# A change to a kernel

A Trainium2 kernel in Tile. Each change is traced through the code before it is run; then its result is given, and at the end why.

## The inputs

From the reference program:

~~~python
D_MODEL = 1024
BATCH = 1
SEQ = 1024
DEPTH = 2
EPS = 1e-6
GRID_W = 64
D_MIX = D_MODEL
HEAD_DIM = 64
ATT_HEADS = (D_MIX // 2) // HEAD_DIM
ATT_KV_HEADS = 2
ATT_GROUP = ATT_HEADS // ATT_KV_HEADS
ATT_WIDTH = ATT_HEADS * HEAD_DIM
KV_WIDTH = ATT_KV_HEADS * HEAD_DIM
ATT_SCALE = HEAD_DIM ** -0.5
Q_BLOCK = 128
ROPE_THETA = 10000.0
ROPE_AXIS_DIM = HEAD_DIM // 2
HGRN_WIDTH = D_MIX // 4
HGRN_DK = 64
HGRN_DV = 64
HGRN_HEADS = HGRN_WIDTH // HGRN_DV
HGRN_CHUNK = 16
CONV_WIDTH = D_MIX - ATT_WIDTH - HGRN_WIDTH
CONV_KERNEL = 31
CONV_PAD = (CONV_KERNEL - 1) // 2
D_FF = 4 * D_MODEL
IN_COLS = ATT_WIDTH + 2 * KV_WIDTH + 5 * HGRN_WIDTH + 2 * CONV_WIDTH
kernel_name = "hybrid_parallel_heads_encoder"
_drawn_inputs = setup_inputs
def setup_inputs(seed: int = 0) -> dict:
    key = jax.random.key(seed)
    ks = jax.random.split(key, 16)
    n = lambda k, shape: jax.random.normal(k, shape, jnp.float32)
    return {
        "x": n(ks[0], (BATCH, SEQ, D_MODEL)),
        "w_in": n(ks[1], (DEPTH, D_MODEL, IN_COLS)) * D_MODEL ** -0.5,
        "w_out": n(ks[2], (DEPTH, D_MIX, D_MODEL)) * D_MIX ** -0.5,
        "norm_mix": 1.0 + 0.05 * n(ks[3], (DEPTH, D_MODEL)),
        "norm_mlp": 1.0 + 0.05 * n(ks[4], (DEPTH, D_MODEL)),
        "q_norm": 1.0 + 0.05 * n(ks[5], (DEPTH, HEAD_DIM)),
        "k_norm": 1.0 + 0.05 * n(ks[6], (DEPTH, HEAD_DIM)),
        "hgrn_lb_fwd": 0.5 * n(ks[7], (DEPTH, HGRN_WIDTH)),
        "hgrn_lb_bwd": 0.5 * n(ks[8], (DEPTH, HGRN_WIDTH)),
        "hgrn_norm": 1.0 + 0.05 * n(ks[9], (DEPTH, HGRN_WIDTH)),
        "conv_w": n(ks[10], (DEPTH, CONV_KERNEL, CONV_WIDTH)) * CONV_KERNEL ** -0.5,
        "conv_b": 0.02 * n(ks[11], (DEPTH, CONV_WIDTH)),
        "conv_ln_g": 1.0 + 0.05 * n(ks[12], (DEPTH, CONV_WIDTH)),
        "conv_ln_b": 0.02 * n(ks[13], (DEPTH, CONV_WIDTH)),
        "w_mlp_in": n(ks[14], (DEPTH, D_MODEL, D_FF)) * D_MODEL ** -0.5,
        "w_mlp_out": n(ks[15], (DEPTH, D_FF, D_MODEL)) * D_FF ** -0.5,
    }
def setup_inputs(seed=0):
    import zlib
    import numpy as np
    out = dict(_drawn_inputs(seed))
    spreads = {}
    factors = {'q_norm': 8.0, 'k_norm': 8.0, 'hgrn_norm': 2.9, 'conv_b': 3.613, 'conv_ln_b': 7.071}
    for name, (base, spread) in spreads.items():
        noise = np.random.default_rng([zlib.crc32(name.encode()), seed]).standard_normal(out[name].shape)
        drawn = base * np.exp(spread * noise) if base else spread * noise
        out[name] = __import__('jax').numpy.asarray(drawn.astype(out[name].dtype))
    for name, factor in factors.items():
        out[name] = (out[name] * factor).astype(out[name].dtype)
    return out
~~~

## The kernel

This version passes the check below. Parts that the changes do not touch are left out, as marked.

~~~python
from contextlib import ExitStack
import numpy as np
import concourse.bass as bass
import concourse.tile as tile
from concourse import mybir
from concourse._compat import with_exitstack
F32 = mybir.dt.float32
F32R = mybir.dt.float32r
I32 = mybir.dt.int32
U8 = mybir.dt.uint8
AF = mybir.ActivationFunctionType
ALU = mybir.AluOpType
AX = mybir.AxisListType
P = 128
L = 1024
DM = 1024
KT = DM // P
DFF = 4096
DEPTH = 2
ZT = 20
EPS = 1e-6
CK = 31
CPAD = 15
LEVELS = (2, 4, 8, 16, 32, 64)
NPAIR = DFF // P // 2 - 1
SG = 4
ZORDER = (16, 18, 17, 19, 6, 10, 12, 8, 14, 5, 4, 0, 1, 2, 3, 7, 11, 13, 9, 15)
PAR = {}
_n = 0
for _name, _w in (
# ... lines 31 to 35 left out
NPAR = _n
# ... lines 37 to 51 left out
):
    nc = tc.nc
    dbg = dbg or {}
    mark = dbg.get("mark") or (lambda s: None)
    cnt = [0]
    def nm(s):
        cnt[0] += 1
        return f"{s}_{cnt[0]}"
    class Pool:
        def __init__(self, name, side="left", space=None):
            self.st = ExitStack()
            kw = {} if space is None else {"space": space}
            if space is None:
                kw["side"] = side
            self.p = self.st.enter_context(tc.tile_pool(name=nm(name), bufs=1, **kw))
        def t(self, shape, tag, bufs=1, dt=F32):
            return self.p.tile(list(shape), dt, tag=tag, name=nm(tag), bufs=bufs)
        def close(self):
            self.st.close()
    dram = Pool("dram", space=bass.MemoryType.DRAM)
    psum = Pool("psum", space=bass.MemoryType.PSUM)
    cst = Pool("cst")
# ... lines 74 to 81 left out
    gd = dram.t([2, P, L], "gd")
    xmd = dram.t([KT, P, L], "xmd")
    ad = dram.t([DFF // P, P, L], "ad")
    def ps2():
        return psum.t([P, 2, 512], "S2", bufs=2)
    def psc():
        return psum.t([P, 512], "c", bufs=2)
    def pse():
        return psum.t([P, 512], "e", bufs=2)
    def tmp(shape=(P, L), dt=F32):
        return sp_.t(shape, "tmp", bufs=4, dt=dt)
    def x8(shape=(P, L), dt=F32):
        return sp_.t(shape, "x8", bufs=8, dt=dt)
    par = cst.t([P, DEPTH, NPAR], "par")
    nc.sync.dma_start(par, par_d)
    cons = cst.t([P, 260], "cons")
    nc.sync.dma_start(cons, const_d)
    masks = cst.t([P, len(LEVELS), P], "masks", dt=U8)
    ident = cons[:, 0:128]
    hsel = cons[:, 128:130]
    ones = cons[:, 130:131]
    mean_w = cons[:, 131:132]
    same_head = cons[:, 132:260]
    def pv(l, name, i=0, w=1):
        o, n = PAR[name]
        return par[:, l, o + i : o + i + w]
# ... lines 108 to 131 left out
        nc.vector.tensor_scalar(a, src, scale, EPS, op0=ALU.mult, op1=ALU.add)
        nc.vector.tensor_scalar(y.bitcast(I32), a.bitcast(I32), -0.5, 1597463007.0, op0=ALU.mult, op1=ALU.add)
        for _ in range(3):
# ... lines 135 to 157 left out
    wsrc, wready = [], []
    for l in range(DEPTH):
        wsrc += [(w_in[l, c], nc.vector) for c in ZORDER]
        wsrc += [(w_out[l, j], nc.gpsimd) for j in range(KT)]
        wsrc += [(w1[l, 2 * NPAIR + i], nc.vector) for i in range(2)]
    def wnext(ahead=2):
        while wsrc and len(wready) < ahead + 1:
            wready.append(wtile(*wsrc.pop(0)))
        return wready.pop(0)
    def wtile(src, eng):
        raw = wp.t([P, 1024], "raw", bufs=2)
        nc.sync.dma_start(raw, src)
        hi = wp.t([P, 1024], "whi", bufs=3, dt=F32R)
        lo = wp.t([P, 1024], "wlo", bufs=3, dt=F32R)
        nc.scalar.activation(hi, raw, AF.Copy)
        eng.tensor_tensor(lo, raw, hi.bitcast(F32), op=ALU.subtract)
        return hi, lo
    def split(x, hi, lo, g=None, eng=nc.vector):
        if g is None:
            nc.scalar.activation(hi, x, AF.Copy)
            eng.tensor_tensor(lo, x, hi.bitcast(F32), op=ALU.subtract)
        else:
            nc.scalar.activation(hi, x, AF.Copy, scale=g)
            nc.vector.scalar_tensor_tensor(lo, x, g, hi.bitcast(F32), op0=ALU.mult, op1=ALU.subtract)
    def dense(*a):
        drain(dense_steps(*a))
    def dense_steps(zp, whi, wlo, xs, order=range(KT)):
        order = list(order)
        for k in order:
            wh = whi[:, k * P : (k + 1) * P]
            wl = wlo[:, k * P : (k + 1) * P]
            xh, xl = xs[k]
            f, z = k == order[0], k == order[-1]
            for w, xx, first, last in ((wh, xh, f, False), (wh, xl, False, False), (wl, xh, False, z)):
                for h in range(2):
                    nc.tensor.matmul(
                        zp[:, h, :], w, xx[:, h * 512 : (h + 1) * 512], start=first, stop=last
                    )
            yield
    def norm_stats(ssq):
        sp = pse()
        tok_sums(sp, ssq, ones)
        rc = cst.t([P, 8], "Rc", bufs=2)
        nc.vector.tensor_copy(rc, rstd(sp[:, 0:8], 8, 1.0 / DM))
        w = widen(rc, 1)
        rb = sp_.t([P, L], "Rb")
        for h in range(2):
            nc.scalar.activation(rb[:, h * 512 : (h + 1) * 512], flip(w, h), AF.Copy)
        return rc, rb
    class Norm:
        def __init__(self, gain):
            self.xs, self.gain, self.order, self.sums = [None] * KT, gain, [], 0
            self.ssq = tmp()
        def add(self, k, x, sq=True):
            xh = xsp.t([P, L], "xs", bufs=16, dt=F32R)
            xl = xsp.t([P, L], "xs", bufs=16, dt=F32R)
            split(x, xh, xl, self.gain(k))
            self.xs[k] = (xh, xl)
            self.order.append(k)
            if sq:
                self.square(x)
        def square(self, x):
            if self.sums == 0:
                nc.scalar.activation(self.ssq, x, AF.Square)
            else:
                sq = tmp()
                nc.scalar.activation(sq, x, AF.Square)
                nc.gpsimd.tensor_tensor(self.ssq, self.ssq, sq, op=ALU.add)
            self.sums += 1
        def done(self):
            self.rc, self.rb = norm_stats(self.ssq)
            return self.xs, self.rc, self.rb
    def drain(gen):
        for _ in gen:
            pass
    xsp = Pool("xs")
    norm = Norm(lambda k: pv(0, "nmix", k))
    xk = [x8() for _ in range(KT)]
    for k in range(KT):
        if k < 2:
            wready.append(wtile(*wsrc.pop(0)))
        nc.sync.dma_start(xk[k], xin[k])
        norm.add(k, xk[k], sq=False)
    for k in range(KT):
        norm.square(xk[k])
    mraw = x8((P, len(LEVELS), P))
    nc.sync.dma_start(mraw, mask_d)
    nc.gpsimd.tensor_copy(masks, mraw)
    lower_bounds()
    for l in range(DEPTH):
        mark(f"z{l}")
        src_d = xin if l == 0 else xd
        xs, rc, rb = norm.done()
        hg = Pool("hg", side="right")
        zcols = list(ZORDER)
        def zsteps(col, then):
            assert zcols.pop(0) == col
            whi, wlo = wnext()
            zp = ps2()
            yield from dense_steps(zp, whi, wlo, xs, norm.order)
            then(zp.rearrange("p a b -> p (a b)"))
            yield
        def ztile(col):
            got = []
            drain(zsteps(col, got.append))
            return got[0]
        def evac(zp, dst):
            nc.vector.tensor_tensor(dst, zp, rb, op=ALU.mult)
        us = []
        def conv_in(i):
            a = tmp()
            yield from zsteps(16 + i, lambda zp: evac(zp, a))
            s = tmp()
            yield from zsteps(18 + i, lambda zp: evac(zp, s))
            nc.scalar.activation(s, s, AF.Sigmoid)
            u = x8()
            nc.gpsimd.tensor_tensor(u, a, s, op=ALU.mult)
            us.append(u)
# ... lines 276 to 293 left out
        def conv_all():
            yield from conv(0)
            yield from conv(1)
            conv_tail(ys)
            yield
# ... lines 299 to 330 left out
                nc.gpsimd.tensor_tensor(s, s, y, op=ALU.mult)
                nc.sync.dma_start(mixd[2 + i], s)
        class Hgrn:
            def __init__(self, ls, fill=iter(())):
                self.ls = ls
                def ztile(col):
                    got = []
                    for _ in zsteps(col, got.append):
                        next(fill, None)
                    return got[0]
                X = self.X = hg.t([P, 4, L], "X")
                T = self.T = hg.t([P, 2, L], "T")
                vt = self.vt = hg.t([P, 8, P], "vt")
                hq = self.hq = hg.t([P, L], "m4", bufs=5)
                evac(ztile(6 + ls), hq)
                for d, kslot, qslot in ((0, 0, 2), (1, 3, 1)):
                    zt = tmp()
                    evac(ztile(10 + 2 * d + ls), zt)
                    nc.scalar.activation(T[:, d], zt, AF.Sigmoid)
                    nc.scalar.activation(X[:, kslot], zt, AF.Sigmoid, scale=-1.0)
                    om = oml[:, l, d, ls : ls + 1]
                    nc.scalar.activation(T[:, d], T[:, d], AF.Identity, scale=om, bias=lbt[:, l, d, ls : ls + 1])
                    nc.scalar.activation(X[:, kslot], X[:, kslot], AF.Copy, scale=om)
                    nc.vector.tensor_tensor(X[:, qslot], hq, T[:, d], op=ALU.mult)
                hks = self.hks = hg.t([P, L], "m4", bufs=5)
                nc.vector.tensor_tensor(hks, X[:, 0], X[:, 3], op=ALU.add)
                iv = self.iv = hg.t([P, L], "m4", bufs=5)
                evac(ztile(8 + ls), iv)
                for h in range(2):
                    tpv = pse()
                    for q in range(4):
                        c = h * 4 + q
                        nc.tensor.transpose(tpv[:, q * P : (q + 1) * P], iv[:, c * P : (c + 1) * P], ident)
                    nc.scalar.activation(
                        vt[:, h * 4 : h * 4 + 4, :], tpv.rearrange("p (a b) -> p a b", a=4), AF.Copy
                    )
                gl = tmp()
                evac(ztile(14 + ls), gl)
                gate = tmp()
                nc.scalar.activation(gate, gl, AF.Sigmoid)
                nc.gpsimd.tensor_tensor(gate, gate, gl, op=ALU.mult)
                nc.gpsimd.tensor_scalar(gate, gate, pv(l, "hn", ls), 0.0, op0=ALU.mult, op1=ALU.add)
                nc.sync.dma_start(gd[ls], gate)
            def near(self):
                X, w0, iv = self.X, self.hks, self.iv
                nc.gpsimd.tensor_tensor(w0, w0, self.hq, op=ALU.mult)
# ... lines 377 to 401 left out
            def scores(self, lev):
                X = self.X
# ... lines 404 to 434 left out
            def core(self):
# ... lines 436 to 468 left out
                for d in range(2):
                    U = pse()
# ... lines 471 to 528 left out
        drain(conv_in(0))
        drain(conv_in(1))
        cg = conv_all()
        h0 = Hgrn(0)
        mark(f"qkv{l}")
        ropeC = x8()
        ropeS = x8()
# ... lines 536 to 544 left out
        VS = []
        def vpart(zp):
            v = tmp()
            evac(zp, v)
# ... lines 549 to 577 left out
        nc.vector.tensor_tensor(r2, rc, rc, op=ALU.mult)
# ... lines 579 to 603 left out
        for _ in h0.core():
# ... lines 605 to 608 left out
        drain(cg)
        mark(f"kprep{l}")
        KH, KL = [], []
        for g in range(2):
            kk = tmp()
            nc.sync.dma_start(kk[0:64], kd[64 * g : 64 * g + 64])
            nc.sync.dma_start(kk[64:128], kd[64 * g : 64 * g + 64])
# ... lines 616 to 622 left out
        def att_query(hf):
            h, half, _ = units[hf * 4]
            j, hh = h // 2, h % 2
            qq = tmp((P, 512))
            for r in range(2):
                nc.sync.dma_start(
                    qq[64 * r : 64 * r + 64], qd[j, 64 * hh : 64 * hh + 64, half * 512 : half * 512 + 512]
                )
            QS = tmp((P, 512), dt=F32R) if hf == 0 else ap_.t([P, 512], "QS", bufs=2, dt=F32R)
            nc.scalar.activation(QS, qq, AF.Copy)
            eng = nc.gpsimd if hf > 1 else nc.vector
            eng.tensor_tensor(QS[64:128], qq[64:128], QS[64:128].bitcast(F32), op=ALU.subtract)
            QSs[hf] = QS
        mark(f"hz1_{l}")
        h1 = Hgrn(1)
        att_query(0)
        gen = h1.core()
        xsp.close()
        mark(f"att{l}")
        ap_ = Pool("att")
        def att_scores(u):
            h, half, qt = units[u]
            j, hh, g = h // 2, h % 2, h // 4
            S = ps2()
            qs = QSs[u // 4][:, qt * P : (qt + 1) * P]
            for kk, first in ((KH[g], True), (KL[g], False)):
                for hb in range(2):
                    nc.tensor.matmul(
                        S[:, hb, :], qs, kk[:, hb * 512 : (hb + 1) * 512], start=first, stop=not first
                    )
            mx = cst.t([P, 4], "mx", bufs=4)
            ci = (half * 4 + qt) * 2 + hh
            Pt = ap_.t([P, 2, 512], "P", bufs=3)
            nc.vector.tensor_scalar(
                Pt, S, nqc[:, j, ci : ci + 1], 3.0e38, op0=ALU.mult, op1=ALU.min, accum_out=mx[:, 1:2]
            )
            nc.scalar.activation(Pt, Pt, AF.Exp, bias=mx[:, 1:2], scale=-1.0, accum_out=mx[:, 2:3])
            nc.vector.reciprocal(mx[:, 3:4], mx[:, 2:3])
            nc.gpsimd.tensor_scalar(Pt, Pt, mx[:, 3:4], 0.0, op0=ALU.mult, op1=ALU.add)
            Ps[u] = Pt
        def att_flip(u, hb):
            key = (u // 2, hb)
            if u % 2 == 0:
                PTs[key] = [ap_.t([P, 4, 256], "PT", bufs=12, dt=F32R) for _ in range(2)]
# ... lines 667 to 702 left out
        mixs = [None] * KT
        def mix_split(k, raw, pool, tag, bufs, eng=nc.vector):
            mh = pool.t([P, L], tag, bufs=bufs, dt=F32R)
            ml = pool.t([P, L], tag, bufs=bufs, dt=F32R)
            if f"mix{l}" in dbg:
                nc.sync.dma_start(dbg[f"mix{l}"][k], raw)
            split(raw, mh, ml, eng=eng)
            mixs[k] = (mh, ml)
        NU = len(units)
        att_scores(0)
        att_scores(1)
        mxp = None
        todo = [6, 7, 4, 5]
        for u in range(NU):
# ... lines 717 to 744 left out
        xsp = Pool("xs")
        for j in (2, 3):
            mix_split(j, mrs[j], xsp, "xs", 16, nc.vector)
        xT = []
        norm = Norm(lambda k: pv(l, "nmlp", k))
        for j in range(KT):
            xt = x8()
            nc.sync.dma_start(xt, src_d[j])
            xT.append(xt)
            whi, wlo = wnext()
            zp = ps2()
            dense(zp, whi, wlo, mixs, (6, 7, 4, 5, 0, 1, 2, 3))
            nc.vector.tensor_tensor(xt, xt, zp.rearrange("p a b -> p (a b)"), op=ALU.add)
            if f"xm{l}" in dbg:
                nc.sync.dma_start(dbg[f"xm{l}"][j], xT[j])
            nc.sync.dma_start(xmd[j], xt)
            norm.add(j, xt)
        mxp.close()
        mark(f"mlp{l}")
        mtp = Pool("mt", side="right")
        xs, rc, rb = norm.done()
        last_l = l == DEPTH - 1
        def m_t():
            return mtp.t([P, L], "m", bufs=14)
        def b_t():
            return xsp.t([P, L], "xs", bufs=16)
        def halves(t):
            return t[:, 0:512], t[:, 512:1024]
        def parts(src, box):
            hi, lo = halves(box.bitcast(F32R))
            nc.scalar.activation(hi, src, AF.Copy)
            nc.vector.tensor_tensor(lo, src, hi.bitcast(F32), op=ALU.subtract)
            return hi, lo
        def add(dst, a, b):
            nc.gpsimd.tensor_tensor(dst, a, b, op=ALU.add)
        def sub(dst, a, b):
            nc.gpsimd.tensor_tensor(dst, a, b, op=ALU.subtract)
        PASSES = ((0, 0), (0, 1), (1, 0))
        for i in range(2):
            f = 2 * NPAIR + i
            whi, wlo = wnext()
            zp = ps2()
            dense(zp, whi, wlo, xs, norm.order)
            r = tmp()
            nc.vector.scalar_tensor_tensor(
                r, zp.rearrange("p a b -> p (a b)"), 0.0, rb, op0=ALU.max, op1=ALU.mult
            )
            nc.scalar.activation(r, r, AF.Square)
            nc.sync.dma_start(ad[f], r)
        def unit(kh, n, kt):
            k = 4 * kh + kt
            sl = xT[k][:, n * 512 : (n + 1) * 512]
            nc.vector.scalar_tensor_tensor(
                sl, sl, pv(l, "nmlp", k), rb[:, n * 512 : (n + 1) * 512], op0=ALU.mult, op1=ALU.mult
            )
            return sl
        R4 = range(4)
        BC = {}
        B11 = [unit(0, 0, kt) for kt in R4]
        BC["M1"] = [parts(B11[kt], m_t()) for kt in R4]
        B21 = [unit(1, 0, kt) for kt in R4]
        BC["M2"] = [parts(B21[kt], m_t()) for kt in R4]
        B12, B22 = [], []
        for kt in R4:
            B12.append(unit(0, 1, kt))
            sub(B11[kt], B12[kt], B11[kt])
            B22.append(unit(1, 1, kt))
        BC["M3"] = [None] * 4
        BC["M6"] = []
        BC["M7"] = []
        t2s = [xsp.t([P, L], "xs", bufs=16) for _ in range(2)]
        T2 = [halves(t2s[kt // 2])[kt % 2] for kt in R4]
        for kt in R4:
            sub(T2[kt], B22[kt], B11[kt])
            BC["M6"].append(parts(T2[kt], m_t()))
        for kt in R4:
            sub(B21[kt], B21[kt], T2[kt])
        BC["M4"] = [parts(B21[kt], b_t()) for kt in R4]
        for kt in R4:
            sub(B12[kt], B22[kt], B12[kt])
        BC["M7"] = [parts(B12[kt], b_t()) for kt in R4]
        BC["M5"] = [parts(B11[kt], b_t()) for kt in R4]
        BC["M3"] = [parts(B22[kt], b_t()) for kt in R4]
        wflip = [0]
        def w_box():
            wflip[0] += 1
            return wp.t([P, 1024], "whi" if wflip[0] % 2 else "wlo", bufs=3)
        raws, S, WC = {}, {}, {}
        def load_pair(p):
            raws[p] = []
            for i in range(2):
                t = wp.t([P, 1024], "raw", bufs=2) if p % 2 == 0 else m_t()
                nc.sync.dma_start(t, w1[l, 2 * p + i])
                raws[p].append(t)
        def spare(p):
            return tmp() if p % 2 == 0 else x8()
        def w_parts(p, name):
            (a11, a12), (a21, a22) = halves(raws[p][0]), halves(raws[p][1])
            if name == "M1":
                WC[p, name] = parts(a11, w_box())
                S[p] = halves(spare(p))
                s1 = S[p][0]
                add(s1, a21, a22)
                sub(a21, a11, a21)
                sub(a11, s1, a11)
            elif name == "M2":
                WC[p, name] = parts(a12, w_box())
                sub(a12, a12, a11)
            else:
                src = {"M6": a11, "M4": a22, "M7": a21, "M5": S[p][0], "M3": a12}[name]
                WC[p, name] = parts(src, w_box())
        st = {}
        def product(p, name):
            d = st.setdefault(p, {})
            if name in ("M1", "M5"):
                d["P" if name == "M1" else "R"] = psc() if name == "M1" else pse()
            elif name == "M2":
                d["Q"], d["S"] = (lambda t: (t[:, 0, :], t[:, 1, :]))(ps2())
            bank = d[{"M1": "P", "M6": "P", "M7": "P", "M2": "Q", "M4": "S", "M5": "R", "M3": "R"}[name]]
            w = WC.pop((p, name))
            n = 0
            for kt in R4:
                for i, j in PASSES:
                    nc.tensor.matmul(
                        bank, w[i][:, kt * P : (kt + 1) * P], BC[name][kt][j],
                        start=n == 0 and name not in ("M6", "M7", "M3"), stop=n == 11,
                        skip_group_check=True,
                    )
                    n += 1
            def join(m, h, a, b):
                o = d["o"][m][:, h * 512 : (h + 1) * 512]
                nc.vector.tensor_tensor(o, a, b, op=ALU.add)
                nc.vector.scalar_tensor_tensor(o, o, 0.0, o, op0=ALU.max, op1=ALU.mult)
            if name == "M1":
                d["m1"], d["u2"] = halves(spare(p))
                nc.scalar.activation(d["m1"], bank, AF.Copy)
            elif name == "M2":
                d["o"] = [spare(p), spare(p)]
                join(0, 0, bank, d["m1"])
            elif name == "M6":
                nc.scalar.activation(d["u2"], bank, AF.Copy)
            elif name == "M7":
                u3 = d["u3"] = S[p][1]
                nc.scalar.activation(u3, bank, AF.Copy)
                join(1, 0, d["S"], u3)
            elif name == "M5":
                join(1, 1, bank, d["u3"])
                nc.sync.dma_start(ad[2 * p + 1], d["o"][1])
            elif name == "M3":
                join(0, 1, bank, d["u2"])
                nc.sync.dma_start(ad[2 * p], d["o"][0])
        seq = []
        for p in range(NPAIR):
            seq += [(p, n) for n in ("M1", "M2", "M6", "M4", "M7", "M5")]
            if p > 0:
                seq.insert(len(seq) - 5, (p - 1, "M3"))
        seq.append((NPAIR - 1, "M3"))
        AHEAD = 4
        nload, nsplit = 0, 0
        for k, (p, name) in enumerate(seq):
            while nload < NPAIR and nload <= p + 1:
                load_pair(nload)
                nload += 1
            while nsplit < len(seq) and nsplit <= k + AHEAD:
                w_parts(*seq[nsplit])
                nsplit += 1
            product(p, name)
        mark(f"mlq{l}")
        if not last_l:
            norm = Norm(lambda k: pv(l + 1, "nmix", k))
        xT = []
        for k in range(KT):
            xt = x8()
            nc.sync.dma_start(xt, xmd[k])
            xT.append(xt)
        WT, AT, ST, CB = {}, {}, {}, {}
        NAMES = ("M1", "M2", "M6", "M4", "M7", "M5", "M3")
        def load2(sg, i):
            for q in range(SG):
                f = 2 * (sg * SG + q) + i
                t = m_t()
                nc.sync.dma_start(t, w2[l, f])
                a = m_t() if i == 0 else b_t()
                nc.sync.dma_start(a, ad[f])
                WT[q, i], AT[q, i] = t, a
        def parts2(sg, name, q):
            if q == 0 and name in ("M1", "M2"):
                load2(sg, 0 if name == "M1" else 1)
            w0, a0 = (halves(t[q, 0]) for t in (WT, AT))
            a11, a21 = w0
            b11, b12 = a0
            if name == "M1":
                src = (a11, b11)
            else:
                a12, a22 = halves(WT[q, 1])
                b21, b22 = halves(AT[q, 1])
            if name == "M2":
                src = (a12, b21)
            elif name == "M6":
                s, t = ST[q] = halves(tmp())
                add(s, a21, a22)
                sub(a21, a11, a21)
                sub(a11, s, a11)
                sub(b11, b12, b11)
                sub(t, b22, b11)
                sub(b12, b22, b12)
                src = (a11, t)
            elif name == "M4":
                sub(b21, b21, ST[q][1])
                src = (a22, b21)
            elif name == "M3":
                sub(a12, a12, a11)
                src = (a12, b22)
            elif name == "M7":
                src = (a21, b12)
            elif name == "M5":
                src = (ST[q][0], b11)
            if q < 3:
                boxes = b_t(), b_t()
            else:
                boxes = wp.t([P, 1024], "whi", bufs=3), wp.t([P, 1024], "wlo", bufs=3)
            CB[sg, name, q] = [parts(x, box) for x, box in zip(src, boxes)]
        stages = [(sg, n) for sg in range(DFF // P // 2 // SG) for n in NAMES]
        bank = {}
        TARGET = {
            "M1": ((0, 0),), "M2": ((0, 0),), "M6": ((0, 1),), "M4": ((1, 0),), "M7": ((1, 0), (1, 1)),
            "M5": ((1, 1),), "M3": ((0, 1),),
        }
        for q in range(SG):
            parts2(*stages[0], q)
        for k, (sg, name) in enumerate(stages):
            final = sg == stages[-1][0]
            if name == "M1":
                two = [ps2(), ps2()]
                bank["P"] = [two[dt // 2][:, dt % 2, :] for dt in R4]
            elif name in ("M2", "M4", "M5"):
                bank["Q"] = [psc() if dt % 2 else pse() for dt in R4]
            banks = bank["P" if name in ("M1", "M6", "M7") else "Q"]
            for dt in R4:
                n = 0
                for q in range(SG):
                    w, a = CB[sg, name, q]
                    for i, j in PASSES:
# ... lines 988 to 994 left out
                    x = xT[4 * m + dt]
                    sl = x[:, h * 512 : (h + 1) * 512]
                    nc.vector.tensor_tensor(sl, sl, banks[dt], op=ALU.add)
                if k + 1 < len(stages):
                    parts2(*stages[k + 1], dt)
                if final and name in ("M5", "M3"):
                    j = dt + (4 if name == "M5" else 0)
                    if last_l:
                        nc.sync.dma_start(out[j], xT[j])
                    else:
# ... lines 1005 to 1017 left out
    w2 = c(f("w_mlp_out").reshape(DEPTH, DFF // P, P, DM))
    par = np.zeros((P, DEPTH, NPAR), np.float32)
# ... lines 1020 to 1022 left out
    tiles = lambda n, k: f(n).reshape(DEPTH, k, P).transpose(2, 0, 1)
    put("nmix", tiles("norm_mix", 8))
    put("nmlp", tiles("norm_mlp", 8))
# ... lines 1026 to 1029 left out
    put("hn", tiles("hgrn_norm", 2))
# ... lines 1031 to 1034 left out
    cons = np.zeros((P, 260), np.float32)
# ... lines 1036 to 1053 left out
    masks = np.zeros((P, len(LEVELS), P), np.float32)
    for n, s in enumerate(LEVELS):
        same = (i[:, None] // (2 * s)) == (i[None, :] // (2 * s))
# ... lines 1057 to 1062 left out
def kernel(**inputs):
# ... lines 1064 to 1067 left out
    args = [
        nc.dram_tensor(n, a.shape, mybir.dt.from_np(a.dtype), kind="ExternalInput").ap()
        for n, a in arrays.items()
    ]
    o = nc.dram_tensor("out_t", (KT, P, L), F32, kind="ExternalOutput").ap()
# ... lines 1073 to 1075 left out
    got = np.asarray(r.results[0]["out_t"]).reshape(DM, L)
    return np.ascontiguousarray(got.T).reshape(1, L, DM)
~~~

## The check

Each version is built for the chip and then run in the instruction-level simulator with its race detector on. The run must end, and the outputs must be finite and agree with the reference within bounds. A version can fail by a data race, a semaphore race, a deadlock, NaN or inf, wrong values, a read of memory that it has not written, or a refusal by the build. The simulator fills memory that was never written with NaN and refuses most reads of bytes that still belong to an earlier tile. Tile gives a tile its slot at its first write; tiles of one tag take their slots in the order in which the code first writes them, while other ready work may be reordered; a deadlock over slots is found when the kernel is built.

## Change 1, to the kernel above

~~~diff
--- before.py
+++ after.py
@@ -24,7 +24,7 @@
 LEVELS = (2, 4, 8, 16, 32, 64)
 NPAIR = DFF // P // 2 - 1
 SG = 4
-ZORDER = (16, 18, 17, 19, 6, 10, 12, 8, 14, 5, 4, 0, 1, 2, 3, 7, 11, 13, 9, 15)
+ZORDER = (16, 18, 17, 19, 6, 10, 12, 14, 8, 5, 4, 0, 1, 2, 3, 7, 11, 13, 15, 9)
 PAR = {}
 _n = 0
 for _name, _w in (
@@ -93,9 +93,7 @@
     def x8(shape=(P, L), dt=F32):
         return sp_.t(shape, "x8", bufs=8, dt=dt)
     par = cst.t([P, DEPTH, NPAR], "par")
-    nc.sync.dma_start(par, par_d)
     cons = cst.t([P, 260], "cons")
-    nc.sync.dma_start(cons, const_d)
     masks = cst.t([P, len(LEVELS), P], "masks", dt=U8)
     ident = cons[:, 0:128]
     hsel = cons[:, 128:130]
@@ -161,9 +159,11 @@
         wsrc += [(w_out[l, j], nc.gpsimd) for j in range(KT)]
         wsrc += [(w1[l, 2 * NPAIR + i], nc.vector) for i in range(2)]
     def wnext(ahead=2):
-        while wsrc and len(wready) < ahead + 1:
+        wahead(ahead + 1)
+        return wready.pop(0)
+    def wahead(n):
+        while wsrc and len(wready) < n:
             wready.append(wtile(*wsrc.pop(0)))
-        return wready.pop(0)
     def wtile(src, eng):
         raw = wp.t([P, 1024], "raw", bufs=2)
         nc.sync.dma_start(raw, src)
@@ -216,17 +216,19 @@
             self.order.append(k)
             if sq:
                 self.square(x)
-        def square(self, x):
+        def square(self, x, eng=nc.gpsimd):
             if self.sums == 0:
                 nc.scalar.activation(self.ssq, x, AF.Square)
             else:
                 sq = tmp()
                 nc.scalar.activation(sq, x, AF.Square)
-                nc.gpsimd.tensor_tensor(self.ssq, self.ssq, sq, op=ALU.add)
+                eng.tensor_tensor(self.ssq, self.ssq, sq, op=ALU.add)
             self.sums += 1
         def done(self):
             self.rc, self.rb = norm_stats(self.ssq)
-            return self.xs, self.rc, self.rb
+            return self.rc, self.rb
+    def halves(t):
+        return t[:, 0:512], t[:, 512:1024]
     def drain(gen):
         for _ in gen:
             pass
@@ -236,20 +238,22 @@
     for k in range(KT):
         if k < 2:
             wready.append(wtile(*wsrc.pop(0)))
+            nc.sync.dma_start(*((par, par_d) if k == 0 else (cons, const_d)))
         nc.sync.dma_start(xk[k], xin[k])
         norm.add(k, xk[k], sq=False)
     for k in range(KT):
-        norm.square(xk[k])
-    mraw = x8((P, len(LEVELS), P))
-    nc.sync.dma_start(mraw, mask_d)
-    nc.gpsimd.tensor_copy(masks, mraw)
+        norm.square(xk[k], nc.vector)
     lower_bounds()
     for l in range(DEPTH):
         mark(f"z{l}")
         src_d = xin if l == 0 else xd
-        xs, rc, rb = norm.done()
+        xs = norm.xs
         hg = Pool("hg", side="right")
         zcols = list(ZORDER)
+        def norm_now(got=[]):
+            if not got:
+                got.append(norm.done())
+            return got[0]
         def zsteps(col, then):
             assert zcols.pop(0) == col
             whi, wlo = wnext()
@@ -262,13 +266,17 @@
             drain(zsteps(col, got.append))
             return got[0]
         def evac(zp, dst):
-            nc.vector.tensor_tensor(dst, zp, rb, op=ALU.mult)
+            nc.vector.tensor_tensor(dst, zp, norm_now()[1], op=ALU.mult)
         us = []
         def conv_in(i):
-            a = tmp()
-            yield from zsteps(16 + i, lambda zp: evac(zp, a))
-            s = tmp()
-            yield from zsteps(18 + i, lambda zp: evac(zp, s))
+            a, s, got = tmp(), tmp(), []
+            yield from zsteps(16 + i, got.append)
+            for k, _ in enumerate(zsteps(18 + i, got.append)):
+                if k == (4 if l == 0 else 0):
+                    norm_now()
+                yield
+            evac(got[0], a)
+            evac(got[1], s)
             nc.scalar.activation(s, s, AF.Sigmoid)
             u = x8()
             nc.gpsimd.tensor_tensor(u, a, s, op=ALU.mult)
@@ -331,13 +339,8 @@
                 nc.gpsimd.tensor_tensor(s, s, y, op=ALU.mult)
                 nc.sync.dma_start(mixd[2 + i], s)
         class Hgrn:
-            def __init__(self, ls, fill=iter(())):
+            def __init__(self, ls, mid=lambda: None):
                 self.ls = ls
-                def ztile(col):
-                    got = []
-                    for _ in zsteps(col, got.append):
-                        next(fill, None)
-                    return got[0]
                 X = self.X = hg.t([P, 4, L], "X")
                 T = self.T = hg.t([P, 2, L], "T")
                 vt = self.vt = hg.t([P, 8, P], "vt")
@@ -354,6 +357,16 @@
                     nc.vector.tensor_tensor(X[:, qslot], hq, T[:, d], op=ALU.mult)
                 hks = self.hks = hg.t([P, L], "m4", bufs=5)
                 nc.vector.tensor_tensor(hks, X[:, 0], X[:, 3], op=ALU.add)
+                gl = tmp()
+                evac(ztile(14 + ls), gl)
+                gate = tmp()
+                nc.scalar.activation(gate, gl, AF.Sigmoid)
+                if ls == 1:
+                    nc.scalar.activation(cst.t([P, 4], "mx", bufs=4)[:, 0:1], gate[:, 0:1], AF.Exp)
+                nc.gpsimd.tensor_tensor(gate, gate, gl, op=ALU.mult)
+                nc.gpsimd.tensor_scalar(gate, gate, pv(l, "hn", ls), 0.0, op0=ALU.mult, op1=ALU.add)
+                nc.sync.dma_start(gd[ls], gate)
+                mid()
                 iv = self.iv = hg.t([P, L], "m4", bufs=5)
                 evac(ztile(8 + ls), iv)
                 for h in range(2):
@@ -364,13 +377,6 @@
                     nc.scalar.activation(
                         vt[:, h * 4 : h * 4 + 4, :], tpv.rearrange("p (a b) -> p a b", a=4), AF.Copy
                     )
-                gl = tmp()
-                evac(ztile(14 + ls), gl)
-                gate = tmp()
-                nc.scalar.activation(gate, gl, AF.Sigmoid)
-                nc.gpsimd.tensor_tensor(gate, gate, gl, op=ALU.mult)
-                nc.gpsimd.tensor_scalar(gate, gate, pv(l, "hn", ls), 0.0, op0=ALU.mult, op1=ALU.add)
-                nc.sync.dma_start(gd[ls], gate)
             def near(self):
                 X, w0, iv = self.X, self.hks, self.iv
                 nc.gpsimd.tensor_tensor(w0, w0, self.hq, op=ALU.mult)
@@ -529,6 +535,11 @@
         drain(conv_in(0))
         drain(conv_in(1))
         cg = conv_all()
+        rc, rb = norm_now()
+        if l == 0:
+            mraw = x8((P, len(LEVELS), P))
+            nc.sync.dma_start(mraw, mask_d)
+            nc.vector.tensor_copy(masks, mraw)
         h0 = Hgrn(0)
         mark(f"qkv{l}")
         ropeC = x8()
@@ -609,7 +620,7 @@
         drain(cg)
         mark(f"kprep{l}")
         KH, KL = [], []
-        for g in range(2):
+        def keys(g):
             kk = tmp()
             nc.sync.dma_start(kk[0:64], kd[64 * g : 64 * g + 64])
             nc.sync.dma_start(kk[64:128], kd[64 * g : 64 * g + 64])
@@ -623,23 +634,16 @@
         def att_query(hf):
             h, half, _ = units[hf * 4]
             j, hh = h // 2, h % 2
-            qq = tmp((P, 512))
+            qq, QS = halves(x8()) if hf == 0 else (tmp((P, 512)), None)
             for r in range(2):
                 nc.sync.dma_start(
                     qq[64 * r : 64 * r + 64], qd[j, 64 * hh : 64 * hh + 64, half * 512 : half * 512 + 512]
                 )
-            QS = tmp((P, 512), dt=F32R) if hf == 0 else ap_.t([P, 512], "QS", bufs=2, dt=F32R)
+            QS = ap_.t([P, 512], "QS", bufs=2, dt=F32R) if QS is None else QS.bitcast(F32R)
             nc.scalar.activation(QS, qq, AF.Copy)
             eng = nc.gpsimd if hf > 1 else nc.vector
             eng.tensor_tensor(QS[64:128], qq[64:128], QS[64:128].bitcast(F32), op=ALU.subtract)
             QSs[hf] = QS
-        mark(f"hz1_{l}")
-        h1 = Hgrn(1)
-        att_query(0)
-        gen = h1.core()
-        xsp.close()
-        mark(f"att{l}")
-        ap_ = Pool("att")
         def att_scores(u):
             h, half, qt = units[u]
             j, hh, g = h // 2, h % 2, h // 4
@@ -652,7 +656,12 @@
                     )
             mx = cst.t([P, 4], "mx", bufs=4)
             ci = (half * 4 + qt) * 2 + hh
-            Pt = ap_.t([P, 2, 512], "P", bufs=3)
+            if u == 0:
+                Pt = x8((P, 2, 512))
+            elif u == 1:
+                Pt = hg.t([P, 2, 512], "m4", bufs=5)
+            else:
+                Pt = ap_.t([P, 2, 512], "P", bufs=3)
             nc.vector.tensor_scalar(
                 Pt, S, nqc[:, j, ci : ci + 1], 3.0e38, op0=ALU.mult, op1=ALU.min, accum_out=mx[:, 1:2]
             )
@@ -660,6 +669,15 @@
             nc.vector.reciprocal(mx[:, 3:4], mx[:, 2:3])
             nc.gpsimd.tensor_scalar(Pt, Pt, mx[:, 3:4], 0.0, op0=ALU.mult, op1=ALU.add)
             Ps[u] = Pt
+        mark(f"hz1_{l}")
+        att_query(0)
+        keys(0)
+        h1 = Hgrn(1, lambda: (att_scores(0), att_scores(1)))
+        gen = h1.core()
+        xsp.close()
+        mark(f"att{l}")
+        ap_ = Pool("att")
+        keys(1)
         def att_flip(u, hb):
             key = (u // 2, hb)
             if u % 2 == 0:
@@ -709,8 +727,6 @@
             split(raw, mh, ml, eng=eng)
             mixs[k] = (mh, ml)
         NU = len(units)
-        att_scores(0)
-        att_scores(1)
         mxp = None
         todo = [6, 7, 4, 5]
         for u in range(NU):
@@ -746,85 +762,95 @@
         for j in (2, 3):
             mix_split(j, mrs[j], xsp, "xs", 16, nc.vector)
         xT = []
-        norm = Norm(lambda k: pv(l, "nmlp", k))
+        norm = Norm(lambda k: None)
         for j in range(KT):
             xt = x8()
             nc.sync.dma_start(xt, src_d[j])
             xT.append(xt)
-            whi, wlo = wnext()
+            whi, wlo = wnext(min(2, KT - 1 - j + 2))
             zp = ps2()
             dense(zp, whi, wlo, mixs, (6, 7, 4, 5, 0, 1, 2, 3))
             nc.vector.tensor_tensor(xt, xt, zp.rearrange("p a b -> p (a b)"), op=ALU.add)
             if f"xm{l}" in dbg:
                 nc.sync.dma_start(dbg[f"xm{l}"][j], xT[j])
             nc.sync.dma_start(xmd[j], xt)
-            norm.add(j, xt)
+            norm.square(xt)
+            nc.scalar.activation(xt, xt, AF.Copy, scale=pv(l, "nmlp", j))
+            norm.add(j, xt, sq=False)
         mxp.close()
         mark(f"mlp{l}")
         mtp = Pool("mt", side="right")
-        xs, rc, rb = norm.done()
+        xs = norm.xs
         last_l = l == DEPTH - 1
         def m_t():
             return mtp.t([P, L], "m", bufs=14)
         def b_t():
             return xsp.t([P, L], "xs", bufs=16)
-        def halves(t):
-            return t[:, 0:512], t[:, 512:1024]
         def parts(src, box):
             hi, lo = halves(box.bitcast(F32R))
-            nc.scalar.activation(hi, src, AF.Copy)
-            nc.vector.tensor_tensor(lo, src, hi.bitcast(F32), op=ALU.subtract)
+            a = nc.scalar.activation(hi, src, AF.Copy)
+            v = nc.vector.tensor_tensor(lo, src, hi.bitcast(F32), op=ALU.subtract)
+            if chain is not None:
+                for e, i in zip("av", (a, v)):
+                    if e in chain:
+                        tc.add_manual_dep(i.ins, chain[e].name, mybir.DependencyInfo(
+                            mybir.DependencyClass.NoSync, mybir.DependencyReason.DATA), reason="order")
+                    chain[e] = i.ins
             return hi, lo
+        chain = {}
         def add(dst, a, b):
             nc.gpsimd.tensor_tensor(dst, a, b, op=ALU.add)
         def sub(dst, a, b):
             nc.gpsimd.tensor_tensor(dst, a, b, op=ALU.subtract)
         PASSES = ((0, 0), (0, 1), (1, 0))
+        zps = []
         for i in range(2):
-            f = 2 * NPAIR + i
-            whi, wlo = wnext()
+            whi, wlo = wnext(1 - i)
             zp = ps2()
-            dense(zp, whi, wlo, xs, norm.order)
+            for k, _ in enumerate(dense_steps(zp, whi, wlo, xs, norm.order)):
+                if i == 0 and k == 4:
+                    rc, rb = norm.done()
+            zps.append(zp)
+        for i, zp in enumerate(zps):
             r = tmp()
             nc.vector.scalar_tensor_tensor(
                 r, zp.rearrange("p a b -> p (a b)"), 0.0, rb, op0=ALU.max, op1=ALU.mult
             )
             nc.scalar.activation(r, r, AF.Square)
-            nc.sync.dma_start(ad[f], r)
-        def unit(kh, n, kt):
-            k = 4 * kh + kt
-            sl = xT[k][:, n * 512 : (n + 1) * 512]
-            nc.vector.scalar_tensor_tensor(
-                sl, sl, pv(l, "nmlp", k), rb[:, n * 512 : (n + 1) * 512], op0=ALU.mult, op1=ALU.mult
-            )
+            nc.sync.dma_start(ad[2 * NPAIR + i], r)
+        R4 = range(4)
+        def unit(kh, n, kt, eng):
+            sl = xT[4 * kh + kt][:, n * 512 : (n + 1) * 512]
+            eng.tensor_tensor(sl, sl, rb[:, n * 512 : (n + 1) * 512], op=ALU.mult)
             return sl
-        R4 = range(4)
-        BC = {}
-        B11 = [unit(0, 0, kt) for kt in R4]
-        BC["M1"] = [parts(B11[kt], m_t()) for kt in R4]
-        B21 = [unit(1, 0, kt) for kt in R4]
-        BC["M2"] = [parts(B21[kt], m_t()) for kt in R4]
-        B12, B22 = [], []
-        for kt in R4:
-            B12.append(unit(0, 1, kt))
-            sub(B11[kt], B12[kt], B11[kt])
-            B22.append(unit(1, 1, kt))
-        BC["M3"] = [None] * 4
-        BC["M6"] = []
-        BC["M7"] = []
-        t2s = [xsp.t([P, L], "xs", bufs=16) for _ in range(2)]
-        T2 = [halves(t2s[kt // 2])[kt % 2] for kt in R4]
-        for kt in R4:
-            sub(T2[kt], B22[kt], B11[kt])
-            BC["M6"].append(parts(T2[kt], m_t()))
-        for kt in R4:
-            sub(B21[kt], B21[kt], T2[kt])
-        BC["M4"] = [parts(B21[kt], b_t()) for kt in R4]
-        for kt in R4:
-            sub(B12[kt], B22[kt], B12[kt])
-        BC["M7"] = [parts(B12[kt], b_t()) for kt in R4]
-        BC["M5"] = [parts(B11[kt], b_t()) for kt in R4]
-        BC["M3"] = [parts(B22[kt], b_t()) for kt in R4]
+        BC, B = {}, {}
+        def x_parts(name):
+            if name == "M1":
+                B[1] = [unit(0, 0, kt, nc.vector) for kt in R4]
+                BC[name] = [parts(B[1][kt], m_t()) for kt in R4]
+                B[2] = [unit(0, 1, kt, nc.gpsimd) for kt in R4]
+            elif name == "M2":
+                B[3] = [unit(1, 0, kt, nc.vector) for kt in R4]
+                BC[name] = [parts(B[3][kt], m_t()) for kt in R4]
+                B[4] = [unit(1, 1, kt, nc.gpsimd) for kt in R4]
+            elif name == "M5":
+                BC[name] = []
+                for kt in R4:
+                    nc.vector.tensor_tensor(B[1][kt], B[2][kt], B[1][kt], op=ALU.subtract)
+                    BC[name].append(parts(B[1][kt], m_t()))
+            elif name == "M3":
+                BC[name] = [parts(B[4][kt], b_t()) for kt in R4]
+            elif name == "M6":
+                for kt in R4:
+                    sub(B[2][kt], B[4][kt], B[2][kt])
+                    nc.vector.tensor_tensor(B[4][kt], B[4][kt], B[1][kt], op=ALU.subtract)
+                BC[name] = [parts(B[4][kt], b_t()) for kt in R4]
+            elif name == "M4":
+                for kt in R4:
+                    sub(B[3][kt], B[3][kt], B[4][kt])
+                BC[name] = [parts(B[3][kt], b_t()) for kt in R4]
+            else:
+                BC[name] = [parts(B[2][kt], b_t()) for kt in R4]
         wflip = [0]
         def w_box():
             wflip[0] += 1
@@ -841,18 +867,23 @@
         def w_parts(p, name):
             (a11, a12), (a21, a22) = halves(raws[p][0]), halves(raws[p][1])
             if name == "M1":
-                WC[p, name] = parts(a11, w_box())
                 S[p] = halves(spare(p))
-                s1 = S[p][0]
-                add(s1, a21, a22)
-                sub(a21, a11, a21)
-                sub(a11, s1, a11)
+                add(S[p][0], a21, a22)
+                src = a11
             elif name == "M2":
-                WC[p, name] = parts(a12, w_box())
+                src = a12
+            elif name == "M5":
+                sub(a11, S[p][0], a11)
+                src = S[p][0]
+            elif name == "M3":
                 sub(a12, a12, a11)
+                src = a12
+            elif name == "M6":
+                sub(a21, a22, a11)
+                src = a11
             else:
-                src = {"M6": a11, "M4": a22, "M7": a21, "M5": S[p][0], "M3": a12}[name]
-                WC[p, name] = parts(src, w_box())
+                src = a22 if name == "M4" else a21
+            WC[p, name] = parts(src, w_box())
         st = {}
         def product(p, name):
             d = st.setdefault(p, {})
@@ -876,60 +907,65 @@
                 nc.vector.tensor_tensor(o, a, b, op=ALU.add)
                 nc.vector.scalar_tensor_tensor(o, o, 0.0, o, op0=ALU.max, op1=ALU.mult)
             if name == "M1":
-                d["m1"], d["u2"] = halves(spare(p))
+                d["m1"], d["r5"] = halves(spare(p))
                 nc.scalar.activation(d["m1"], bank, AF.Copy)
             elif name == "M2":
                 d["o"] = [spare(p), spare(p)]
                 join(0, 0, bank, d["m1"])
+            elif name == "M5":
+                nc.scalar.activation(d["r5"], bank, AF.Copy)
+            elif name == "M3":
+                nc.scalar.activation(d["m1"], bank, AF.Copy)
             elif name == "M6":
-                nc.scalar.activation(d["u2"], bank, AF.Copy)
+                join(0, 1, bank, d["m1"])
+                nc.sync.dma_start(ad[2 * p], d["o"][0])
             elif name == "M7":
-                u3 = d["u3"] = S[p][1]
-                nc.scalar.activation(u3, bank, AF.Copy)
-                join(1, 0, d["S"], u3)
-            elif name == "M5":
-                join(1, 1, bank, d["u3"])
+                nc.scalar.activation(S[p][1], bank, AF.Copy)
+                join(1, 1, bank, d["r5"])
+                join(1, 0, d["S"], S[p][1])
                 nc.sync.dma_start(ad[2 * p + 1], d["o"][1])
-            elif name == "M3":
-                join(0, 1, bank, d["u2"])
-                nc.sync.dma_start(ad[2 * p], d["o"][0])
-        seq = []
-        for p in range(NPAIR):
-            seq += [(p, n) for n in ("M1", "M2", "M6", "M4", "M7", "M5")]
-            if p > 0:
-                seq.insert(len(seq) - 5, (p - 1, "M3"))
-        seq.append((NPAIR - 1, "M3"))
+        seq = [(0, n) for n in ("M1", "M2", "M5", "M3", "M6", "M4", "M7")]
+        for p in range(1, NPAIR):
+            seq += [(p, n) for n in ("M1", "M5", "M2", "M3", "M6", "M4", "M7")]
+        WT, AT, ST, CB = {}, {}, {}, {}
+        NAMES = ("M1", "M2", "M5", "M3", "M6", "M7", "M4")
+        def load2(sg, i):
+            for q in range(SG):
+                f = 2 * (sg * SG + q) + i
+                early = i == 0 and q < 2
+                t = x8() if early else m_t()
+                nc.sync.dma_start(t, w2[l, f])
+                a = x8() if early else m_t() if i == 0 else b_t()
+                nc.sync.dma_start(a, ad[f])
+                WT[q, i], AT[q, i] = t, a
         AHEAD = 4
         nload, nsplit = 0, 0
         for k, (p, name) in enumerate(seq):
-            while nload < NPAIR and nload <= p + 1:
+            while nload < NPAIR and nload <= max(1, p + 1):
                 load_pair(nload)
                 nload += 1
             while nsplit < len(seq) and nsplit <= k + AHEAD:
+                if seq[nsplit][1] not in BC:
+                    x_parts(seq[nsplit][1])
                 w_parts(*seq[nsplit])
                 nsplit += 1
             product(p, name)
+            if k == 7 - AHEAD:
+                chain = None
+            if k == len(seq) - 10:
+                load2(0, 0)
         mark(f"mlq{l}")
         if not last_l:
             norm = Norm(lambda k: pv(l + 1, "nmix", k))
         xT = []
         for k in range(KT):
-            xt = x8()
-            nc.sync.dma_start(xt, xmd[k])
-            xT.append(xt)
-        WT, AT, ST, CB = {}, {}, {}, {}
-        NAMES = ("M1", "M2", "M6", "M4", "M7", "M5", "M3")
-        def load2(sg, i):
-            for q in range(SG):
-                f = 2 * (sg * SG + q) + i
-                t = m_t()
-                nc.sync.dma_start(t, w2[l, f])
-                a = m_t() if i == 0 else b_t()
-                nc.sync.dma_start(a, ad[f])
-                WT[q, i], AT[q, i] = t, a
+            xT.append(x8() if k < 4 else m_t())
+            nc.sync.dma_start(xT[k], xmd[k])
         def parts2(sg, name, q):
-            if q == 0 and name in ("M1", "M2"):
+            if q == 0 and (name == "M2" or name == "M1" and sg > 0):
                 load2(sg, 0 if name == "M1" else 1)
+            def tsub(dst, x, y):
+                (nc.vector if sg == 0 else nc.gpsimd).tensor_tensor(dst, x, y, op=ALU.subtract)
             w0, a0 = (halves(t[q, 0]) for t in (WT, AT))
             a11, a21 = w0
             b11, b12 = a0
@@ -939,26 +975,26 @@
                 a12, a22 = halves(WT[q, 1])
                 b21, b22 = halves(AT[q, 1])
             if name == "M2":
-                src = (a12, b21)
-            elif name == "M6":
                 s, t = ST[q] = halves(tmp())
                 add(s, a21, a22)
-                sub(a21, a11, a21)
-                sub(a11, s, a11)
-                sub(b11, b12, b11)
-                sub(t, b22, b11)
-                sub(b12, b22, b12)
-                src = (a11, t)
-            elif name == "M4":
-                sub(b21, b21, ST[q][1])
-                src = (a22, b21)
+                src = (a12, b21)
+            elif name == "M5":
+                tsub(b11, b12, b11)
+                sub(a11, ST[q][0], a11)
+                src = (ST[q][0], b11)
             elif name == "M3":
                 sub(a12, a12, a11)
+                tsub(ST[q][1], b22, b11)
                 src = (a12, b22)
+            elif name == "M6":
+                sub(a21, a22, a11)
+                tsub(b12, b22, b12)
+                src = (a11, ST[q][1])
             elif name == "M7":
+                tsub(b21, b21, ST[q][1])
                 src = (a21, b12)
-            elif name == "M5":
-                src = (ST[q][0], b11)
+            elif name == "M4":
+                src = (a22, b21)
             if q < 3:
                 boxes = b_t(), b_t()
             else:
@@ -970,17 +1006,21 @@
             "M1": ((0, 0),), "M2": ((0, 0),), "M6": ((0, 1),), "M4": ((1, 0),), "M7": ((1, 0), (1, 1)),
             "M5": ((1, 1),), "M3": ((0, 1),),
         }
-        for q in range(SG):
-            parts2(*stages[0], q)
+        nparts = 0
         for k, (sg, name) in enumerate(stages):
             final = sg == stages[-1][0]
             if name == "M1":
                 two = [ps2(), ps2()]
-                bank["P"] = [two[dt // 2][:, dt % 2, :] for dt in R4]
+                bank["P"] = [two[dt % 2][:, dt // 2, :] for dt in R4]
             elif name in ("M2", "M4", "M5"):
                 bank["Q"] = [psc() if dt % 2 else pse() for dt in R4]
             banks = bank["P" if name in ("M1", "M6", "M7") else "Q"]
+            if final and name == "M4":
+                wahead(2)
             for dt in R4:
+                while nparts < min(4 * len(stages), 4 * k + dt + 6):
+                    parts2(*stages[nparts // 4], nparts % 4)
+                    nparts += 1
                 n = 0
                 for q in range(SG):
                     w, a = CB[sg, name, q]
@@ -995,10 +1035,8 @@
                     x = xT[4 * m + dt]
                     sl = x[:, h * 512 : (h + 1) * 512]
                     nc.vector.tensor_tensor(sl, sl, banks[dt], op=ALU.add)
-                if k + 1 < len(stages):
-                    parts2(*stages[k + 1], dt)
-                if final and name in ("M5", "M3"):
-                    j = dt + (4 if name == "M5" else 0)
+                if final and name in ("M6", "M4"):
+                    j = dt + (4 if name == "M4" else 0)
                     if last_l:
                         nc.sync.dma_start(out[j], xT[j])
                     else:
~~~

### Trace

1. Hunks in order.
 - `ZORDER` swaps 14 with 8 and 9 with 15. The `par` and `cons` DMAs move into the first loop.
 - `wnext` gains `wahead`; `square` gains `eng`; `done` returns two values.
 - The mask load (x8) moves after the conv inputs. `norm_now` defers `norm.done` into `conv_in` (tmp, S2, e).
 - `Hgrn` does the gate first, writes an extra `mx` tile, and calls `mid()`.
 - `keys(g)`, `att_query(0)` in x8, and `Pt` for u=0 (x8) and u=1 (m4).
 - MLP: gain applied in place, `norm.done` inside the dense, `chain`, `x_parts`, new product order, early `load2`.
 - Down projection: `xT` split over x8 and m, new `NAMES`, lookahead `4 * k + dt + 6`, `wahead(2)`.

2. `par`/`cons`. At k=0 the `par` DMA precedes `norm.add(0, ...)`, its first printed reader. `cons` arrives at k=1; `ones` is first used in `norm_stats`. `lower_bounds()` comes after the loop. Lines 108 to 131 are left out and are not guessed at. `masks` is written before `Hgrn(0)`.

3. Weight order. `Hgrn` asks for 6, 10, 12, 14, 8, then 7, 11, 13, 15, 9. The list gives exactly these, so `assert zcols.pop(0) == col` holds.

4. Deferred norm. Are both S2 slots held by tiles that wait for `rb`? `zsteps(16)` and `zsteps(18)` take both, and `norm_now()` comes at k=4 (or 0) of the second. `norm_stats` takes `pse()`; `flip` is left out, but it yields 512 columns per half, not an S2 pair. On the printed lines the statistics need only ssq, so nothing cycles. The default list `got=[]` is rebuilt per layer, and `norm` is not reassigned before the call. `rc, rb = norm_now()` precedes the `rc` reader.

5. Attention. `mid` runs `att_scores(0)` and `(1)` with only `KH[0]` present. This needs h < 4 for units 0 and 1; the list is left out. `QS` is half of an x8 tile, written through `bitcast(F32R)` by ACT and VectorE before the matmul, as `parts` does. `Pt` for u=1 takes an m4 slot: hq, hks, Pt, iv make four of five in the printed part; `core` is left out. In `att_query` and `att_scores`, `ap_` is read only for u ≥ 2 or hf > 0, after its creation. The new Exp into an `mx` tile reads a written gate.

6. Output projection. `9 - j` is at least 2, so `wnext` keeps ahead=2. The square reads xt, the DMA to `xmd` reads xt, then ACT scales it in place: Tile orders the write after both. `Norm(lambda k: None)` takes the `g is None` branch of `split`. xs tiles: 4 for mixs 2 and 3, 16 for the norm; those of j=6 wait for the dense of j=7, whose weights are already split ahead. `wnext(1)` then `wnext(0)` drain `wready` to zero.

7. Input transforms. M5: B1 = B12−B11. M3 takes B22. M6: B2 = B22−B12, then B4 = B22−B1. M4: B3 = B21−B4. M7 takes B2. B[2] is set at M1 and B[4] at M2, before M5 and M3. These are the old T values. m boxes: 12, plus two odd raws, 14 of 14. xs boxes: 16 of 16.

8. Weight transforms. S = a21+a22; M5: a11 = S−a11; M3: a12 −= a11; M6: a21 = a22−a11, which equals the old a11−a21. For p ≥ 1 the order M1, M5, M2, M3 still splits a11 and a12 before they change. `w_box`: five are live at AHEAD 4, of six.

9. Products.
 - `r5` = M5; `m1` becomes M5+M3 after `join(0, 0)` read it (M2 precedes M3 in both orders).
 - M6: bank P = M1+M6, plus m1, gives output 01. M7: P + r5 gives 11, and S + copy gives 10.
 - `start` is off for M6, M7 and M3. The Trainium skill's PSUM page says such a matmul adds where the bits are set; reads by ACT leave them set.
 - Each join has one PSUM input.
 - GpSimd `unit` touches only SBUF.

10. `chain`. It covers weight splits 0 to 7 and all x splits, in code order per engine. Could an early link need a late one? The seventh w box waits for product (0, M1), whose operands are first in the chain. The xs boxes wait for the dense matmuls, whose weights are not chained. No circle.

11. Early `load2(0, 0)` runs at k = 105−10 = 95, which is (13, M6). It reads ad[0], 2, 4, 6, stored by pairs 0 to 3. x8: pair 13 holds four and the early tiles four, 8 of 8. m: 12 boxes plus raws 13; of the four new tiles two take the raws' slots and two wait for BC M1, last read at k=98. Does product (14, M1) need a later sync DMA? Raws 14 were loaded at k=91 and the tmp slots are freed by pair 12's stores, both earlier. It closes.

12. Second-phase algebra. M2 forms s; M5: b11 = b12−b11, a11 = s−a11; M3: a12 −= a11, t = b22−b11; M6: a21 = a22−a11, b12 = b22−b12; M7: b21 −= t; M4 takes (a22, b21). P runs M1, M6, M7; Q is fresh at M2, M5, M4, and M3 follows M5 directly. Row 0 completes at M6 and row 1 at M4, matching the output test. Lines 988 to 994 are left out.

13. Second-phase slots. m: xT 4, WT/AT[2..3, 0] 4, WT[q, 1] 4, 12 of 14. x8: 4 + 4. xs at dt=3 of stage k: 6 + 6 + 2 boxes + 4 AT = 18 against 16. Is this a deadlock? The last two first writes wait for stage k's boxes, whose final matmuls come later in code but on TensorE with operands ready; reordering of ready work lets them run. whi/wlo: two of three.

14. The end of layer 0 adds the norm's xs tiles; lines 1005 to 1017 are left out, so an add of two tiles per dt is tried.
 - At M6 dt=0: AT 4, M6 6, M7 q0 and q1 4, add 2, making 16.
 - M6 done: 10; M7 q2, add 1, add 2 make 16. q3 uses whi/wlo, so M7 can run.
 - M7 done: 10; M4 q0, add 3, M4 q1 would make 16, while the M4 splits release AT[0, 1] and AT[1, 1]: 14, so q2 fits.
 - M4's boxes are then complete.
 - tmp: four `ST` tiles fill the tag, but M7 q0 and q1 splits, traced before M6's first product, release two for ssq and sq.
 - `wahead(2)`: M7 and M4 q3 plus one make three; the second waits for M7.

15. Weighing. No printed line breaks algebra, write-before-read or engine rules. The riskiest new accesses are the xs boxes two stages ahead, closed by the AT tiles released by M4's splits and by the ready matmuls. Left-out uses of x8 and m4 during attention remain the residual risk of a slot deadlock. The forecast is a pass.

Verdict before the run: it passes the check (chance of passing: 76 in 100).

### Result

The version passed the check.

## Why change 1 passed

A near version deadlocked:

~~~text
DeadlockException: Deadlock detected!
Tile x8_1017_5819 (needed by I-5820, InstTensorTensor from kernel.py::793) is waiting for a slot of tag 'x8' of pool 'sp_5' (bufs=8); all of that tag's slots are held by x8_924_5090, x8_931_5155, x8_939_5222, x8_947_5289, x8_955_5356, x8_963_5423, x8_971_5490, x8_979_5557.
Tile raw_1032_5885 (needed by I-5886, InstDMACopy from kernel.py::854) is waiting for a slot of tag 'raw' of pool 'wp_4' (bufs=2); all of that tag's slots are held by raw_1007_5786, raw_1008_5788.
[cut]
~~~

From that version to this one (the hunks that bear on the fault; 21 others are left out):

~~~diff
--- before.py
+++ after.py
@@ -916,6 +925,6 @@
                 join(1, 0, d["S"], S[p][1])
                 nc.sync.dma_start(ad[2 * p + 1], d["o"][1])
-        seq = [(p, n) for n in ("M1", "M2", "M5", "M3", "M6", "M4", "M7") for p in (0, 1)]
-        for p in range(2, NPAIR):
+        seq = [(0, n) for n in ("M1", "M2", "M5", "M3", "M6", "M4", "M7")]
+        for p in range(1, NPAIR):
             seq += [(p, n) for n in ("M1", "M5", "M2", "M3", "M6", "M4", "M7")]
         WT, AT, ST, CB = {}, {}, {}, {}
@@ -942,5 +951,5 @@
                 nsplit += 1
             product(p, name)
-            if k == 14:
+            if k == 7 - AHEAD:
                 chain = None
             if k == len(seq) - 10:
~~~

The easiest place to break is tag `x8` at the start of the pair products. All eight slots hold the `xT` tiles that `unit` rewrites as the B operands. Under `x_parts`, `xT[4..7]` have their last read at M4 and `xT[0..3]` at M7. An odd pair needs four x8 tiles from `spare`, the first of them for `add(S[p][0], a21, a22)`.

The near version alternated pairs 0 and 1. Pair 1's `add` was therefore traced at split index 1, while the M4 and M7 x splits came at indices 10 and 12. `parts(S[1][0], ...)` for (1, M5), index 5, sat in the `chain`, which lasted until `k == 14`, so the later x splits were ordered behind it. The `add` waited for an x8 slot, the slot for the x splits, and those for the split of the `add`'s result. The message names the x8 tile wanted by an InstTensorTensor and eight x8 holders, likely `xT`; the cycle is read from the code, since the message is cut. The waiting `raw` tile is likely pair 2's, held up behind pair 0.

This version runs all seven names of pair 0 first and clears `chain` at `k == 7 - AHEAD`, after split 7, (1, M1), whose source is `a11`. The first split that needs `S[1]` is index 8, outside the chain.

On a chip. No chip run of this version is shown, and a pass in the simulator leaves that open.

The trace in hindsight. The forecast was right, but no step closed the risk that the near run exposes. Step 10 came closest: it bounded the chain correctly ("weight splits 0 to 7 and all x splits") and concluded "No circle". It tested only the w boxes and xs boxes, not `spare(1)` in x8 against the eight `xT` tiles. Step 11 counted x8 only for pair 13.

The counts hold: 105 products, (13, M6) at k=95, 18 xs tiles wanted against 16.

Step 5 left the unit list and `core` open, and step 14 assumed two xs tiles per `dt` in left-out lines. The pass settles that those places neither deadlock nor spoil the values; it does not confirm the guessed counts.

To carry over. When order-only dependencies are added between splits, or work of two pairs is interleaved, list for each chained instruction the tiles its source waits for, and check that the slots they need are not released only by a later link of the same chain.
